# A change to a kernel

A Trainium2 kernel in raw Bass. Each change is traced through the code before it is run; then its result is given, and at the end why.

## The inputs

From the reference program:

~~~python
D_MODEL = 1024
BATCH = 1
SEQ = 256
DEPTH = 2
CTX_LEN = 256
GRID_W = 64
N_MIXERS = 2
N_HGRN = (DEPTH + 1) // 2
N_MAMBA = DEPTH // 2
EPS = 1e-6
HG_HEADS = 8
HG_KDIM = 128
HG_VDIM = D_MODEL // HG_HEADS
HG_KEY = HG_HEADS * HG_KDIM
HG_CHUNK = 16
HG_IN = 3 * HG_KEY + 2 * D_MODEL
HG_SPLITS = [HG_KEY, HG_KEY + D_MODEL, 2 * HG_KEY + D_MODEL, 3 * HG_KEY + D_MODEL]
MB_EXPAND = 2
MB_INNER = MB_EXPAND * D_MODEL
MB_HEADDIM = 64
MB_HEADS = MB_INNER // MB_HEADDIM
MB_GROUPS = 8
MB_HPG = MB_HEADS // MB_GROUPS
MB_STATE = 128
MB_GN = MB_GROUPS * MB_STATE
MB_CONV = 3
MB_CONV_CH = MB_INNER + 2 * MB_GN
MB_CHUNK = 64
MB_IN = MB_INNER + MB_CONV_CH + 2 * MB_HEADS
D_FF = 2816
kernel_name = 'hybrid_hgrn2_mamba2_prefix_dit'
_drawn_inputs = setup_inputs
def setup_inputs(seed: int = 0) -> dict:
    key = jax.random.key(seed)
    ks = jax.random.split(key, 24)
    nrm = lambda k, shape, s: jax.random.normal(k, shape, jnp.float32) * s
    D = D_MODEL
    dt0 = jnp.exp(jax.random.uniform(ks[15], (N_MAMBA, 2, MB_HEADS), jnp.float32)
                  * (math.log(0.1) - math.log(0.001)) + math.log(0.001))
    return {
        'x': nrm(ks[0], (BATCH, SEQ, D), 1.0),
        'c': nrm(ks[1], (BATCH, D), 1.0),
        'ctx': nrm(ks[2], (BATCH, CTX_LEN, D), 1.0),
        'c_ctx': nrm(ks[3], (D,), 1.0),
        'ada_w': nrm(ks[4], (DEPTH, D, 6 * D), D ** -0.5),
        'ada_b': nrm(ks[5], (DEPTH, 6 * D), 0.02),
        'pre_norm': 1.0 + nrm(ks[6], (DEPTH, 2, D), 0.05),
        'post_norm': 1.0 + nrm(ks[7], (DEPTH, 2, D), 0.05),
        'hg_w_in': nrm(ks[8], (N_HGRN, D, HG_IN), D ** -0.5),
        'hg_w_out': nrm(ks[9], (N_HGRN, D, D), D ** -0.5),
        'hg_norm': 1.0 + nrm(ks[10], (N_HGRN, D), 0.05),
        'hg_lb_logits': nrm(ks[11], (2, N_HGRN + 1, HG_KEY), 0.5),
        'mb_w_in': nrm(ks[12], (N_MAMBA, D, MB_IN), D ** -0.5),
        'mb_conv_w': nrm(ks[13], (N_MAMBA, MB_CONV, MB_CONV_CH), MB_CONV ** -0.5),
        'mb_conv_b': nrm(ks[14], (N_MAMBA, MB_CONV_CH), 0.02),
        'mb_dt_bias': dt0 + jnp.log(-jnp.expm1(-dt0)),
        'mb_a_log': jnp.log(jax.random.uniform(ks[16], (N_MAMBA, 2, MB_HEADS), jnp.float32, 1.0, 16.0)),
        'mb_d': 1.0 + nrm(ks[17], (N_MAMBA, MB_HEADS), 0.1),
        'mb_norm': 1.0 + nrm(ks[18], (N_MAMBA, MB_INNER), 0.05),
        'mb_w_out': nrm(ks[19], (N_MAMBA, MB_INNER, D), MB_INNER ** -0.5),
        'ffn_w_up': nrm(ks[20], (DEPTH, D, 2 * D_FF), D ** -0.5),
        'ffn_conv_w': nrm(ks[21], (DEPTH, 3, 3, D_FF), 1.0 / 3.0),
        'ffn_conv_b': nrm(ks[22], (DEPTH, D_FF), 0.02),
        'ffn_w_down': nrm(ks[23], (DEPTH, D_FF, D), D_FF ** -0.5),
    }
def setup_inputs(seed=0):
    import zlib
    import numpy as np
    out = dict(_drawn_inputs(seed))
    spreads = {}
    factors = {'mb_conv_b': 6.017, 'mb_d': 19.395, 'ffn_conv_b': 5.205}
    for name, (base, spread) in spreads.items():
        noise = np.random.default_rng([zlib.crc32(name.encode()), seed]).standard_normal(out[name].shape)
        drawn = base * np.exp(spread * noise) if base else spread * noise
        out[name] = jnp.asarray(drawn.astype(out[name].dtype))
    for name, factor in factors.items():
        out[name] = (out[name] * factor).astype(out[name].dtype)
    return out
~~~

## The kernel

This version passes the check below. Parts that the changes do not touch are left out, as marked.

~~~python
from contextlib import ExitStack
import concourse.bass as bass
from concourse import mybir
F32 = mybir.dt.float32
F32R = mybir.dt.float32r
U32 = mybir.dt.uint32
ALU = mybir.AluOpType
ACT = mybir.ActivationFunctionType
P = 128
D = 1024
SEQ = 256
T = 2 * SEQ
KT = D // P
# ... lines 14 to 21 left out
MB_GROUPS = 8
# ... lines 23 to 38 left out
    def wait(self, n=None):
# ... lines 40 to 60 left out
        before = (self.total, dict(self.count))
# ... lines 62 to 73 left out
    def empty(self, ins, by, key):
        self.read[by] += 1
        assert self.by[key] == (by, self.read[by]), key
        ins.then_inc(self.freed[by], 1)
    def wait_emptied(self, eng, key):
        by, n = self.by[key]
        eng.wait_ge(self.freed[by], n)
    def bank(self, key):
        return self.index[key][1]
# ... lines 83 to 86 left out
    def wait_ready(self, eng, key):
        eng.wait_ge(self.ready, self.index[key][0])
# ... lines 89 to 93 left out
    at, out = 0, {}
# ... lines 95 to 98 left out
PROWS, NPROWS = rows(("c", 8), ("c_ctx", 8), ("ada_b", 96), ("pre", 32), ("post", 32), ("hg_norm", 8),
                     ("lb", 32), ("mb_cw", 96), ("mb_cb", 32), ("mb_norm", 16), ("ff_cb", 44), ("ff_cw", 396))
PSLOTS = -(-NPROWS // P)
def program(nc, a, out):
# ... lines 103 to 111 left out
    yT = sb(ctx, "yT", [P, KT, T])
    hh = sb(ctx, "hh", [P, KT, T], F32R)
    hl = sb(ctx, "hl", [P, KT, T], F32R)
# ... lines 115 to 135 left out
    bank = [ctx.enter_context(nc.psum_tensor(f"bank{i}", [P, 512], F32)) for i in range(8)]
    xrow = yT[:, :, :].rearrange("p a b -> p (a b)").rearrange("p (t c) -> p t c", t=4)
# ... lines 138 to 213 left out
    psum_ready = sem("psum_ready")
    plan = PsumPlan(psum_ready, {"act": sem("psum_freed_by_act"), "dve": sem("psum_freed_by_dve")})
# ... lines 216 to 245 left out
    for h in range(HEADS + 2):
        p = h - 1
        G, S = h < HEADS, 0 <= p < HEADS
# ... lines 249 to 320 left out
    def mkey(key, by):
        plan.add(key, 3 + ring["s"] % 4, by)
        ring["s"] += 1
    GROUPS = MB_GROUPS
    for g in range(GROUPS + 2):
        p, q = g - 1, g - 2
        G, S, Q = g < GROUPS, 0 <= p < GROUPS, q >= 0
        if G:
            gkey(("xs", g, 0), "dve")
        if g == 0:
            plan.add(("dt",), 3, "dve")
        if S:
            mkey(("tx", p, 0), "act")
            mkey(("tx", p, 1), "act")
            mkey(("tb", p), "act")
            mkey(("cb", p), "dve")
        if g == 1:
            mkey(("am", LATE + 7), "act")
            mkey(("tk", 0), "dve")
            mkey(("tk", 1), "dve")
            mkey(("cd",), "dve")
        if G:
            gkey(("xs", g, 1), "dve")
        if S:
            mkey(("row", p, 0, 0), "dve")
            mkey(("row", p, 0, 1), "dve")
        if g == 1:
            mkey(("at", LATE + 7), "dve")
        if G:
            gkey(("b", g), "dve")
        if g == MB_GROUPS:
            mkey(("am", LATE + 8), "act")
        if S:
            mkey(("st", p, 0), "dve")
            mkey(("st", p, 1), "dve")
            mkey(("row", p, 1, 0), "dve")
            mkey(("row", p, 1, 1), "dve")
        if g == 0:
            plan.add(("at", LATE + 5), 6, "dve")
            plan.add(("c", g), 7, "dve")
            plan.add(("at", LATE + 6), 5, "dve")
        elif G:
            gkey(("c", g), "dve")
        if g == MB_GROUPS + 1:
            plan.add(("am", LATE + 9), 6, "act")
        if Q:
            mkey(("yt", q), "act")
        if S:
            mkey(("off", p, 0), "dve")
            mkey(("off", p, 1), "dve")
        if g == MB_GROUPS:
            mkey(("at", LATE + 8), "dve")
        if G:
            gkey(("z", g), "act")
        if S:
            plan.add(("dg", p), 7, "dve")
    for m in range(KT):
        plan.add(("y", 1, m), m % 3, "act")
        if m == 1:
            plan.add(("at", LATE + 9), 6, "dve")
            plan.add(("am", LATE + 10), 3, "act")
        if m == 3:
            plan.add(("at", LATE + 10), 3, "dve")
    plan_sums(1, 0, (4, 5))
    plan.add(("am", LATE + 11), 6, "act")
    plan_ffn(1)
    plan.add(("ss", 1, 1), 7, "act")
    for half in range(2):
        for t in range(2):
            plan.add(("out", t, half), 2 * t + half, "dve")
    subs, done_at, lo_of, at = [], [], [], {}
    lo_count = {"dve": 0, "pool": 0}
    def sub(key, n, c, src, done, by="dve"):
        at[key] = len(subs)
        lo_count[by] += 1
        subs.append((n, c, src))
        done_at.append(plan.index[done][0] if isinstance(done, tuple) else done)
        lo_of.append((by, lo_count[by]))
    def cols(w, k0, nk, c0, c):
        return w[k0 * P:(k0 + nk) * P, c0:c0 + c].rearrange("(k p) c -> p k c", p=P)
    w_in = a["hg_w_in"][0]
    for h in range(HEADS):
        for name, c0 in (("v", D), ("g", 4 * D), ("q", 0)):
            sub((name, h), SUB, P, cols(w_in, 0, KT, c0 + h * P, P), (name, h))
        for d in range(2):
            sub(("f", h, d), SUB, P, cols(w_in, 0, KT, (2 + d) * D + h * P, P), ("f", h, d))
    for m in range(KT):
        sub(("y", 0, m), SUB, P, cols(a["hg_w_out"][0], 0, KT, m * P, P), ("y", 0, m))
    def by_vector(l, half, c, part):
        return l == 1 and part == 0 and c % 2 == 0 and (half == 1 or c >= 6)
    def plan_ffn_subs(l):
# ... lines 412 to 425 left out
    C0, DT0 = B0 + MB_GROUPS * P, B0 + 2 * MB_GROUPS * P
    sub(("dt",), 512, 64, cols(m_in, 0, KT, DT0, 64), ("dt",))
    for g in range(MB_GROUPS):
        for i in range(2):
            sub(("xs", g, i), SUB, P, cols(m_in, 0, KT, XS0 + (2 * g + i) * P, P), ("xs", g, i))
# ... lines 431 to 460 left out
    hf_ready, hh_ready, hl_ready = sem("hf_ready"), sem("hh_ready"), sem("hl_ready")
    yl_ready = sem("yl_ready")
# ... lines 463 to 486 left out
    act_step, dve_step, pool_step = sem("act_step"), sem("dve_step"), sem("pool_step")
    ss_prev = {}
    N_PDMA = [0]
    pgroups = [("c", a["c"].rearrange("b (n q) -> (b n) q", q=P)),
# ... lines 491 to 498 left out
               ("mb_norm", a["mb_norm"].rearrange("l (n q) -> (l n) q", q=P)),
# ... lines 500 to 529 left out
    def prm(name, i, n=1):
        r = PROWS[name] + i
        return pv[:, r:r + n]
# ... lines 533 to 592 left out
        after = {at["up", 0, 0, 0, 0] + 12: (LATE + 5,), at["down", 0, 1, 0, 0] + 7: (LATE + 6,), at["z", 0, 0]: (LATE + 7,),
                 at["z", 2, 0]: (LATE + 8,), at["m", 3, 1]: (LATE + 9, LATE + 10), at["m", 4, 1]: (LATE + 11,)}
# ... lines 595 to 605 left out
    def _(pool):
        step = Steps(pool, pool_step)
# ... lines 608 to 621 left out
        step(pool.affine_select(out=maskf[:, 0, :], in_=maskf[:, 0, :], compare_op=ALU.is_ge, fill=0.0, base=0,
                                pattern=[[1, P]], channel_multiplier=-1))
        step(pool.affine_select(out=maskf[:, 1, :], in_=maskf[:, 1, :], compare_op=ALU.is_ge, fill=0.0, base=0,
                                pattern=[[-1, P]], channel_multiplier=1))
        step.wait()
        pool.tensor_copy(mask[:, :, :], maskf[:, :, :]).then_inc(consts, 1)
        def part(n, i=0):
            size = subs[n][0]
            pool.wait_ge(w_hi, i * 4 + (n + 1))
            pool.tensor_tensor(slot(wlp, n, 0, size), wraw[:, n % SLOTS, 0:size], slot(whp, n, 0, size).bitcast(F32),
                               ALU.subtract).then_inc(w_lo["pool"], 1)
        def split_rest(l, w):
            for half in range(2):
# ... lines 635 to 642 left out
                def low(i, c):
                    pool.wait_ge(fh_ready, i * 2 + (t0 + c + 1))
                    pool.tensor_tensor(fl[:, bass.ds(i * 2 + c, 1), 0:w], prod[:, c % 2, 0:w].unsqueeze(1),
                                       fh[:, bass.ds(i * 2 + c, 1), 0:w].bitcast(F32), ALU.subtract).then_inc(fl_ready, 1)
# ... lines 647 to 664 left out
                        add_square(3, m, w)
        def y_low(n, ks):
            for k in ks:
                pool.wait_ge(hh_ready, (2 * n + 1) * KT + n * KT + k + 1)
                pool.tensor_tensor(hl[:, k, :], yT[:, k, :], hh[:, k, :].bitcast(F32), ALU.subtract).then_inc(yl_ready, 1)
        def add_square(n, m, w):
            if 1 <= m < KT - 1:
                pool.wait_ge(sq_ready, KT * n + m + 1)
                if m > 1:
                    pool.wait_ge(sq_added, adds_ahead(n) + m - 1)
                pool.tensor_tensor(sq[:, m % 2, 0:w], sq[:, m % 2, 0:w], sq[:, 1 - m % 2, 0:w], ALU.add).then_inc(sq_added, 1)
        def norm_low(i, n):
            hh0 = (2, 3, 5)[i] * KT
            for k in range(KT):
                pool.wait_ge(hh_ready, hh0 + k + 1)
                pool.tensor_tensor(hl[:, k, 0:n], tmp[:, k % 2, 0:n], hh[:, k, 0:n].bitcast(F32), ALU.subtract).then_inc(hl_ready, 1)
        pool.wait_ge(ke_ready, 2 * HEADS)
        y_low(0, range(2, KT - 1))
        norm_low(0, T)
        split_rest(0, T)
        norm_low(1, T)
        pool.wait_ge(x_new, KT + 1)
        step(pool.memset(tri[:, :], 1.0))
        step.wait()
        step(pool.affine_select(out=tri[:, :], in_=tri[:, :], compare_op=ALU.is_ge, fill=0.0, base=-1,
                                pattern=[[-1, P]], channel_multiplier=1))
        step.wait()
        pool.tensor_copy(past[:, :], tri[:, :]).then_inc(tri_ready, 1)
        hd = lambda x, n: x.rearrange("p t (j c) -> p t j c", c=HD)
        pool.wait_ge(dt_dve, 5)
        for g in range(MB_GROUPS):
            plan.wait_emptied(pool, ("tx", g, 1))
            if g >= 1:
                plan.wait_ready(pool, ("dg", g - 1))
                pool.wait_ge(off_done, g)
            for d in range(2):
                r = slice(32 * d + 4 * g, 32 * d + 4 * g + 4)
                scale = lambda w, t0, n: w[:, t0:t0 + n, r].unsqueeze(3).to_broadcast([P, n, 4, HD])
                pool.tensor_tensor(hd(wx[d][:, 0:2, :], 2), hd(xtok[:, 2:4, :], 2), scale(wtk, 2, 2), ALU.mult)\
                    .then_inc(scaled_ready, 1)
                pool.tensor_tensor(hd(wx[d][:, 2:3, :], 1), hd(xtok[:, d:d + 1, :], 1), scale(wtk, d, 1), ALU.mult)\
                    .then_inc(scaled_ready, 1)
# ... lines 707 to 713 stand in the diff
    def _(act):
        step = Steps(act, act_step)
        sqx, sqy = [0], [0]
        def split_hi(n, i=0, per=0, piece=None):
            size = subs[n][0]
            act.wait_ge(w_landed[n % SLOTS], i * 16 + 16 * (n // SLOTS + 1))
            if piece is not None:
                act.wait_ge(first_piece, piece)
            elif n >= SLOTS:
                act.wait_ge(psum_ready, i * per + done_at[n - SLOTS])
            act.activation(slot(whp, n, 0, size), wraw[:, n % SLOTS, 0:size], ACT.Copy).then_inc(w_hi, 1)
        def square(m, src, n, y=False):
            if m >= 2:
                user, ahead = (sq_added, adds_ahead(sqy[0])) if y else (sq_used, sqx[0] * (KT - 1))
                if y and sqy[0] == 0 and m == KT - 1:
                    act.wait_ge(both_ready, HEADS)
                else:
                    act.wait_ge(user, ahead + m - 1)
            last = y and sqy[0] == 0 and m == KT - 1
            act.activation(sq_last if last else sq[:, m % 2, 0:n], src, ACT.Square).then_inc(sq_ready, 1)
            if m == KT - 1:
                (sqy if y else sqx)[0] += 1
        hf = [0]
        def rsqrt(key, n, dim, keep=None, square=None, hold=None):
            plan.wait_ready(act, key)
            ins = act.activation(rstd[:, 0:n], bank[plan.bank(key)][:, 0:n], ACT.Ln, scale=1.0 / dim, bias=eps[:, 0:1])
            if keep is None:
                plan.empty(ins, "act", key)
                plan.wait_emptied(act, key)
            else:
                step(ins)
                step.wait()
            ins = act.activation(rstd[:, 0:n], rstd[:, 0:n], ACT.Exp, scale=-0.5)
            ins.then_inc(rstd_ready, 1)
            if square is not None:
                act.wait_ge(rstd_ready, square)
                act.activation(rsq[:, 0:n], rstd[:, 0:n], ACT.Square).then_inc(rsq_ready, 1)
                plan.wait_free(act, hold)
                act.activation(bank[plan.bank(hold)][:, 0:n], rstd[:, 0:n], ACT.Copy).then_inc(rb_ready, 1)
            if keep is not None:
                plan.empty(act.activation(keep[:, 0:n], bank[plan.bank(key)][:, 0:n], ACT.Copy), "act", key)
        def second_rsqrt(i, n):
# ... lines 756 to 761 left out
        def shift_high(i, l, s, n=T):
            for m in range(KT):
# ... lines 764 to 775 left out
                act.activation(hh[:, m, 0:n], t[:, 0:n], ACT.Copy).then_inc(hh_ready, 1)
        def h_high(n=T, ms=range(KT)):
            for m in ms:
                hf[0] += 1
                act.wait_ge(hf_ready, hf[0])
                act.activation(hh[:, m, 0:n], tmp[:, m % 2, 0:n], ACT.Copy).then_inc(hh_ready, 1)
# ... lines 782 to 836 left out
        def gate_exps(h, d):
# ... lines 838 to 846 left out
            if end:
                y_high((0,), "ot")
            split_hi(5 * h + 7 + d)
            if end:
                y_high((1,), "ot")
# ... lines 852 to 889 left out
        def y_high(ks, key):
            for k in ks:
                plan.wait_emptied(act, (key, k))
                act.activation(hh[:, k, :], yT[:, k, :], ACT.Copy).then_inc(hh_ready, 1)
        for h in range(HEADS):
            p = h - 1
            S = p >= 0
# ... lines 897 to 930 left out
        y_high(range(2, KT - 2), "ot")
        ada_rows(LATE + 1)
        ke_rows(HEADS - 1, 1)
        y_high((KT - 2,), "ot")
        head_square(HEADS - 1)
        head_rsqrt(HEADS - 1)
        y_high((KT - 1,), "ot")
        ada_rows(LATE + 2)
        for m in range(KT):
# ... lines 940 to 943 left out
            plan.empty(act.activation(yT[:, m, :], bank[plan.bank(key)][:, :], ACT.Copy), "act", key)
            plan.wait_emptied(act, key)
            square(m, yT[:, m, :], T, y=True)
            if 4 <= m < KT - 1:
                split_hi(at[key] + SLOTS)
        def ffn_act(l, n, next_subs):
            silu_table()
            for half in range(2):
# ... lines 952 to 998 left out
                if half == 0:
                    r0, reads = ffp[l, half, "down"]
                    def down_tile(i, c, j0=0):
                        act.wait_ge(psum_ready, i * 2 + (r0 + c + 1))
                        act.activation(yT[:, bass.ds(i * 2 + c, 1), 0:n], bank[4 + c % 2][:, 0:n].unsqueeze(1), ACT.Copy)\
# ... lines 1004 to 1015 left out
                else:
                    exp_ln_tables()
                    for m in range(KT):
# ... lines 1019 to 1022 left out
                        square(m, yT[:, m, 0:n], n, y=True)
                        if l == 1:
                            if m >= 2:
                                act.wait_ge(gy_used, m - 1)
                            act.activation(conv[:, m % 2, 0:n], yT[:, m, 0:n], ACT.Copy, scale=gsc[:, 1, 1, m, 0:1])\
# ... lines 1028 to 1051 left out
        def centre(g, i, key, dst, n, tile):
            plan.wait_ready(act, key)
            act.activation(dst, bank[plan.bank(key)][:, 0:n], ACT.Identity, scale=prm("mb_cw", 32 + tile),
                           bias=prm("mb_cb", tile)).then_inc(centre_ready, 1)
# ... lines 1056 to 1075 left out
        for g in range(MB_GROUPS + 2):
            p, q = g - 1, g - 2
            G, S, Q = g < MB_GROUPS, 0 <= p < MB_GROUPS, q >= 0
# ... lines 1079 to 1099 left out
            if g == MB_GROUPS:
                plan.wait_ready(act, ("z", g - 1))
                y_high(range(1), "yt")
            if g == MB_GROUPS + 1:
                y_high((KT - 2,), "yt")
            if G:
                if S:
                    plan.wait_ready(act, ("tx", p, 0))
                centre(g, 0, ("xs", g, 0), xf[:, 0, :], T, 2 * g)
                split_hi(at["z", g, 0])
            if g == 1:
                ada_rows(LATE + 7)
            if Q:
                act.wait_ge(yg_ready, q + 1)
                act.activation(sq[:, 0, :], yg[:, :], ACT.Square).then_inc(ygsq_ready, 1)
            if G:
                centre(g, 1, ("xs", g, 1), xf[:, 1, :], T, 2 * g + 1)
                split_hi(at["z", g, 1])
            if g == 0:
                split_hi(at["z", g, 0] + 2)
                dt_rates()
            if g == 1:
                dt_exps()
            if g == MB_GROUPS:
                y_high(range(1, KT - 2), "yt")
            if Q:
                act.wait_ge(ygms_ready, q + 1)
                step(act.activation(msq[:, 1, :], msq[:, 0, :], ACT.Ln, scale=1.0 / 256, bias=eps[:, 0:1]))
                step.wait()
                act.activation(msq[:, 1, :], msq[:, 1, :], ACT.Exp, scale=-0.5).then_inc(ygr_ready, 1)
            if G:
                centre(g, 2, ("b", g), bf[:, g % 2, :], T, 16 + g)
                if g:
                    split_hi(at["z", g, 0] + 2)
            if g == MB_GROUPS:
                ada_rows(LATE + 8)
            if S:
                for d in range(2):
                    key = ("st", p, d)
                    plan.wait_ready(act, key)
                    if p >= 1:
                        plan.wait_ready(act, ("off", p - 1, 1))
                    act.activation(hs[:, d, :], bank[plan.bank(key)][:, 0:256], ACT.Copy).then_inc(hs_ready, 1)
                decays(p, 0)
                decays(p, 1)
            if G:
                centre(g, 3, ("c", g), cf[:, g % 2, :], SEQ, 24 + g)
                split_hi(at["z", g, 0] + 3)
            if g == MB_GROUPS + 1:
                ada_rows(LATE + 9)
# ... lines 1150 to 1160 stand in the diff
                for key, dst in ((("xs", g, 0), xf[:, 0, :]), (("xs", g, 1), xf[:, 1, :]), (("b", g), bf[:, g % 2, :]),
                                 (("c", g), cf[:, g % 2, :])):
                    plan.wait_emptied(act, key)
                    act.activation(dst, dst, ACT.Silu).then_inc(conv_silu, 1)
                key = ("z", g)
                plan.wait_ready(act, key)
                plan.empty(act.activation(sz[:, g % 2, :, :], bank[plan.bank(key)][:, :].rearrange("p (t c) -> p t c", c=256),
# ... lines 1168 to 1174 stand in the diff
                for j in range(2):
                    split_hi(at["m", m, j] + SLOTS)
            plan.wait_ready(act, key)
            plan.empty(act.activation(yT[:, m, 0:SEQ], bank[plan.bank(key)][:, 0:SEQ], ACT.Copy), "act", key)
            plan.wait_emptied(act, key)
            square(m, yT[:, m, 0:SEQ], SEQ, y=True)
            if 1 <= m < KT - 1:
                for j in range(2):
                    split_hi(at["m", m, j] + SLOTS)
            if m == 1:
                ada_rows(LATE + 10)
        split_hi(at["m", KT - 1, 0] + SLOTS)
        rsqrt(("ss", 1, 0), SEQ, D, square=6, hold=("r", 1, 0))
        split_hi(at["m", KT - 1, 1] + SLOTS)
        ada_rows(LATE + 11)
        second_rsqrt(2, SEQ)
        shift_high(2, 1, 1, SEQ)
        ffn_act(1, SEQ, False)
        key = ("ss", 1, 1)
        plan.wait_ready(act, key)
        plan.empty(act.activation(rstd[:, 0:2], bank[7][:, 0:2], ACT.Ln, scale=1.0 / D, bias=eps[:, 0:1]), "act", key)
        plan.wait_emptied(act, key)
        act.activation(rstd[:, 0:2], rstd[:, 0:2], ACT.Exp, scale=-0.5).then_inc(rstd_ready, 1)
    @block.vector
    def _(dve):
        step = Steps(dve, dve_step)
        V = dve
        def split_lo(n, i=0, lo=0, hi=None):
            size = subs[n][0]
            hi = size if hi is None else hi
            if lo == 0:
                dve.wait_ge(w_hi, i * 4 + (n + 1))
            s = n % SLOTS
            ins = dve.tensor_tensor(slot(wlp, n, lo, hi), wraw[:, s, lo:hi], slot(whp, n, lo, hi).bitcast(F32), ALU.subtract)
            if hi == size:
                ins.then_inc(w_lo["dve"], 1)
        def ada_add(n):
            key = ("at", n)
            plan.wait_ready(dve, key)
            src = bank[plan.bank(key)][:, :].rearrange("p (c j b) -> p c j b", c=4, j=4)[:, :, :, 0:2]
            step.wait()
            plan.empty(V.tensor_reduce(ared[:, :, :], src.rearrange("p c j b -> p c b j"), mybir.AxisListType.X, ALU.add),
# ... lines 1217 to 1220 left out
            step(V.tensor_tensor(dst, ared[:, :, :], prm("ada_b", j, 4).unsqueeze(2).to_broadcast([P, 4, 2]), ALU.add))
# ... lines 1222 to 1224 left out
        def norm_scales(l, s, ks=slice(0, KT)):
            w = prm("pre", (2 * l + s) * KT, KT)[:, ks].unsqueeze(2).to_broadcast([P, ks.stop - ks.start, 2])
# ... lines 1227 to 1230 left out
        def gate_scales(l, s):
            w = prm("post", (2 * l + s) * KT, KT).unsqueeze(2).to_broadcast([P, KT, 2])
# ... lines 1233 to 1235 left out
        def products(i, l, s, m, n):
# ... lines 1237 to 1241 left out
            for b in range(n // SEQ):
                r = slice(b * SEQ, (b + 1) * SEQ)
                ins = V.scalar_tensor_tensor(out=Bm[:, r], in0=yT[:, m, r], scalar=gsc[:, l, s, m, b:b + 1],
# ... lines 1245 to 1249 left out
            A, S = a_sums[i], sq_last if i == 0 and m == KT - 1 else sq[:, m % 2, :]
# ... lines 1251 to 1269 left out
        def variance(l, s, n, early):
            split_lo(early)
# ... lines 1272 to 1287 left out
        def add_and_norm(l, s, n, rows, weight=None):
# ... lines 1289 to 1292 left out
            def turn(m):
                ins = V.tensor_tensor(bank[6][:, at6(m):at6(m) + n], yT[:, m, 0:n], bank[plan.bank(first)][:, 0:n], ALU.mult)
# ... lines 1295 to 1302 left out
            for m in range(KT):
# ... lines 1304 to 1329 left out
                if m == 1 and weight is not None:
                    split_lo(weight)
            hhn[0] += KT
        xn, rn, norms = [0], [0], [0]
        def modulated(l, s, n=T, ms=range(KT)):
# ... lines 1335 to 1339 left out
            for m in range(ms[0], ms[-1] + 2):
# ... lines 1341 to 1351 left out
                if m > ms[0]:
                    k = m - 1
                    dve.wait_ge(hh_ready, hhn[0] + k + 1)
                    V.tensor_tensor(hl[:, k, 0:n], tmp[:, k % 2, 0:n], hh[:, k, 0:n].bitcast(F32),
                                    ALU.subtract).then_inc(hl_ready, 1)
# ... lines 1357 to 1384 left out
        for j in range(3):
            split_lo(j)
# ... lines 1387 to 1396 left out
        split_lo(3)
# ... lines 1398 to 1400 left out
        lg = prm("lb", 0, 32).rearrange("p (d i k) -> p d i k", d=2, i=2)
        step(V.tensor_tensor(lbt[:, 2, :, :], lg[:, :, 0, :], lg[:, :, 1, :], ALU.max))
        step.wait()
        step(V.tensor_tensor(lbt[:, 0, :, :], lg[:, :, 0, :], lbt[:, 2, :, :], ALU.subtract))
        V.tensor_tensor(lbt[:, 1, :, :], lg[:, :, 1, :], lbt[:, 2, :, :], ALU.subtract).then_inc(lb_step, 1)
# ... lines 1406 to 1441 left out
        def y_low(k):
            dve.wait_ge(hh_ready, KT + k + 1)
            V.tensor_tensor(hl[:, k, :], yT[:, k, :], hh[:, k, :].bitcast(F32), ALU.subtract).then_inc(yl_ready, 1)
# ... lines 1445 to 1453 left out
        def head_out(r):
            key = ("ot", r)
            plan.wait_ready(dve, key)
            ins = V.scalar_tensor_tensor(out=yT[:, r, :], in0=bank[plan.bank(key)][:, :], scalar=prm("hg_norm", r),
# ... lines 1458 to 1463 left out
        def gate_products(h, d):
# ... lines 1465 to 1474 left out
            if end:
                y_low(0)
# ... lines 1477 to 1482 left out
            if end:
                y_low(1)
# ... lines 1485 to 1496 left out
            small = step(V.tensor_tensor(s[:, 2, :], C[:, last::CH], C[:, mid::CH], ALU.subtract))
            V.tensor_tensor(ch(B), ch(C), ch(C)[:, :, mid:mid + 1].to_broadcast([P, NCH, CH]), ALU.subtract).then_inc(d_ready, 1)
            step.wait(small)
            step(V.tensor_tensor(s[:, 1, :], s[:, 0, :], s[:, 2, :], ALU.subtract))
# ... lines 1501 to 1505 left out
            V.tensor_tensor(tiles(s[:, 2, :]), tiles(s[:, 0, :])[:, :, end:end + 1].to_broadcast([P, 4, 4]), tiles(s[:, 1, :]),
                            ALU.subtract)
            V.tensor_tensor(tiles(s[:, 3, :]), tiles(s[:, 1, :]), tiles(s[:, 0, :])[:, :, half_end:half_end + 1].to_broadcast([P, 4, 4]),
                            ALU.subtract)
            step(V.tensor_tensor(pairs(s[:, 4, :]), pairs(s[:, 1, :]), pairs(s[:, 0, :])[:, :, first:first + 1].to_broadcast([P, 8, 2]),
                                 ALU.subtract))
# ... lines 1512 to 1514 left out
            if h < HEADS - 1:
                split_lo(5 * h + 6 + d)
            elif d == 0:
                split_lo(5 * h + 7)
# ... lines 1519 to 1538 left out
        for h in range(HEADS):
            p = h - 1
            S = p >= 0
# ... lines 1542 to 1545 left out
            if h:
                split_lo(5 * h + 3)
# ... lines 1548 to 1557 left out
            split_lo(5 * h + 4)
# ... lines 1559 to 1562 left out
            split_lo(5 * h + 5)
            if h == HEADS - 1:
                split_lo(5 * h + 6)
# ... lines 1566 to 1570 left out
        split_lo(at["y", 0, 3])
# ... lines 1572 to 1580 left out
        y_low(KT - 1)
# ... lines 1582 to 1586 left out
        split_lo(at["y", 0, 4])
        u0 = at["up", 0, 0, 0, 0]
        for m, pieces in enumerate(((at["y", 0, 5],), (at["y", 0, 6],), (at["y", 0, 7],), (), (u0,), (u0 + 1,), (u0 + 2,), ())):
            plan.wait_emptied(dve, ("y", 0, m))
            products(0, 0, 0, m, T)
            for w in pieces:
                split_lo(w)
# ... lines 1594 to 1613 left out
        def ffn_dve(l, n, next_subs):
            tp = taps(l, n)
            for half in range(2):
# ... lines 1617 to 1623 left out
                def tile(i, c, first=False):
                    u = c % 2
                    up = 2 * c if half == 0 and c in (2, 3) else 2 * u
                    if first and half == 0 and l == 0:
                        split_lo(u0 + 4)
# ... lines 1629 to 1640 left out
                def quarter(n, i, c, j):
                    lo, copied = 256 * j, 2 * (c // 2 + 1) + (2 * ((FH[0] - 6) // 2) if half else -4)
                    dve.wait_ge(hi_copied, i * 2 + copied)
                    ins = dve.tensor_tensor(slot(wlp, n, lo, lo + 256), wraw[:, n % SLOTS, lo:lo + 256],
                                            bank[6 + j // 2][:, lo % 512:lo % 512 + 256], ALU.subtract)
# ... lines 1646 to 1666 left out
                if half == 0:
                    with dve.Fori(0, KT // 2 - 1) as i:
                        for j in range(4):
                            split_lo(d0 + 4 + j, i)
# ... lines 1671 to 1673 left out
                    else:
# ... lines 1675 to 1677 left out
                        split_lo(d0 + 2 * KT)
                else:
                    for m in range(KT):
                        if m < KT - 2 and l == 0:
                            for j in range(2):
                                split_lo(d0 + 2 * m + 4 + j)
# ... lines 1684 to 1687 left out
                        plan.empty(V.tensor_tensor(yT[:, m, 0:n], bank[plan.bank(key)][:, 0:n], yT[:, m, 0:n], ALU.add),
                                   "dve", key)
                        plan.wait_emptied(dve, key)
                        if m < KT - 2 and l == 1:
                            for j in range(2):
                                split_lo(d0 + 2 * m + 4 + j)
                        if l == 0:
                            products(1, 0, 1, m, n)
                            if m == 0:
                                norm_scales(1, 0)
                        if m == KT - 2 and next_subs:
                            for j in range(2):
                                split_lo(d0 + 2 * m + 4 + j)
        psum_freed_dve = plan.freed["dve"]
        ffn_dve(0, T, True)
        variance(0, 1, T, at["b", 0] - 1)
        add_and_norm(0, 1, T, LATE + 5, at["b", 0])
        u, e, w = dtw[:, 0, :], dtw[:, 1, :], dtw[:, 2, :]
        def dt_bias():
            key = ("dt",)
            plan.wait_ready(dve, key)
            dve.wait_ge(mbs_landed, 64)
            plan.empty(V.tensor_scalar(u, bank[plan.bank(key)][0:64, :], mbs[:, 0:1], None, ALU.add), "dve", key)
            plan.wait_emptied(dve, key)
            V.scalar_tensor_tensor(out=e, in0=u, scalar=-1.0, in1=u, op0=ALU.mult, op1=ALU.min).then_inc(dt_dve, 1)
        def dt_rest():
            dve.wait_ge(dt_act, 1)
            step(V.tensor_scalar(w, e, 1.0, None, ALU.add))
            step.wait()
            V.scalar_tensor_tensor(out=e, in0=w, scalar=1.0, in1=e, op0=ALU.subtract, op1=ALU.subtract).then_inc(dt_dve, 1)
        def dt_steps():
            dve.wait_ge(dt_act, 3)
            step(V.tensor_tensor(w, w, e, ALU.subtract))
            step.wait()
            step(V.scalar_tensor_tensor(out=dtf[:, :], in0=u, scalar=0.0, in1=w, op0=ALU.max, op1=ALU.add))
            step.wait()
            step(V.tensor_scalar(e, dtf[:, :], acol[:, 0:1], -1.0, ALU.mult, ALU.mult))
        def dt_sums():
            step.wait()
            ends = []
            for d in range(2):
                r = slice(32 * d, 32 * d + 32)
                for lo, hi in ((0, P), (P, SEQ), (SEQ, T)):
                    c = slice(lo, hi) if d == 0 else slice(hi - 1, lo - 1 if lo else None, -1)
                    ins = V.tensor_tensor_scan(atf[r, c], ones[r, 0:1].to_broadcast([32, hi - lo]), dtw[r, 1, c], 0.0,
                                               ALU.mult, ALU.add)
                    if (d, lo) != (1, SEQ):
# ... lines 1735 to 1740 stand in the diff
            for r in (slice(0, 64), slice(64, P)):
                V.tensor_copy(identr[r, :], ident[0:64, 0:64])
            step(V.tensor_copy(ahl[0:64, :], atf[:, 0:SEQ]))
            step.wait()
            step(V.tensor_tensor(ahl[64:P, :], atf[:, 0:SEQ], ahl[0:64, :].bitcast(F32), ALU.subtract))
        def dt_diagonals():
            dve.wait_ge(dt_act, 5)
            step(V.tensor_scalar(dg[:, 0:64], ident[0:64, 0:64], acol[:, 1:2], None, ALU.mult))
            V.tensor_scalar(dg[:, 64:96], ident[0:64, 0:32], mbs[:, 2:3], None, ALU.mult).then_inc(dt_dve, 1)
        def dt_by_token():
            key = ("tk", 0)
            plan.wait_ready(dve, key)
            b = bank[plan.bank(key)][:, :].rearrange("p (i t r) -> p i t r", i=2, r=64)
            V.tensor_copy(dtk[:, :, :], b[:, 0, :, :])
            plan.empty(V.tensor_copy(wtk[:, :, :], b[:, 1, :, :]), "dve", key)
            plan.wait_emptied(dve, key)
            V.tensor_scalar(lnd[:, :, :], dtk[:, 0:2, :], 2.0 ** -126, None, ALU.max)
            key = ("tk", 1)
            plan.wait_ready(dve, key)
            plan.empty(V.tensor_copy(atk[:, :, :], bank[plan.bank(key)][:, 0:P].rearrange("p (t r) -> p t r", r=64)), "dve", key)
            key = ("cd",)
            plan.wait_ready(dve, key)
            plan.wait_emptied(dve, ("tk", 1))
            ins = V.tensor_copy(bc[:, :], bank[plan.bank(key)][:, 0:96])
            plan.empty(ins, "dve", key)
            dve.wait_ge(dt_act, 6)
            V.tensor_tensor(wtk[:, :, :], wtk[:, :, :], dtk[:, :, :], ALU.mult).then_inc(dt_dve, 1)
            dve.wait_ge(dt_act, 8)
            step(V.tensor_tensor(ats[:, :, :], atk[:, :, :], lnd[:, :, :], ALU.subtract))
        def conv_taps(g, i, key, dst, n, tile):
            dve.wait_ge(centre_ready, 4 * g + i + 1)
            b, t = n // SEQ, bank[plan.bank(key)][:, 0:n].rearrange("p (b t) -> p b t", t=SEQ)
            o = dst.rearrange("p (b t) -> p b t", t=SEQ)
            step(V.scalar_tensor_tensor(out=o[:, :, 1:SEQ], in0=t[:, :, 0:SEQ - 1], scalar=prm("mb_cw", tile),
                                        in1=o[:, :, 1:SEQ], op0=ALU.mult, op1=ALU.add))
            step.wait()
            plan.empty(V.scalar_tensor_tensor(out=o[:, :, 0:SEQ - 1], in0=t[:, :, 1:SEQ], scalar=prm("mb_cw", 64 + tile),
                                              in1=o[:, :, 0:SEQ - 1], op0=ALU.mult, op1=ALU.add), "dve", key)
        def segments(p, d, i):
            key = ("row", p, d, i)
            plan.wait_ready(dve, key)
# ... lines 1782 to 1784 left out
            plan.empty(V.tensor_tensor(wd[d][i][:, :, :, :], bank[plan.bank(key)][:, :].rearrange("p (j t l) -> p j t l", j=2, t=2),
                                       ats[:, :, r:r + 2].rearrange("p t j -> p j t").unsqueeze(3).to_broadcast([P, 2, 2, P]),
                                       ALU.subtract), "dve", key)
# ... lines 1788 to 1797 left out
        for g in range(MB_GROUPS + 2):
            p, q = g - 1, g - 2
            G, S, Q = g < MB_GROUPS, 0 <= p < MB_GROUPS, q >= 0
            if g == 0:
                split_lo(at["c", 0])
            if g == 1:
                dt_diagonals()
            if Q:
# ... lines 1806 to 1808 left out
                if q >= 1:
                    plan.wait_ready(dve, ("yt", q - 1))
# ... lines 1811 to 1815 left out
            if G:
                conv_taps(g, 0, ("xs", g, 0), xf[:, 0, :], T, 2 * g)
                split_lo(at["z", g, 0])
                if g == 0:
                    split_lo(at["z", g, 1])
# ... lines 1821 to 1843 left out
            if G:
                conv_taps(g, 1, ("xs", g, 1), xf[:, 1, :], T, 2 * g + 1)
                if g == 0:
                    split_lo(at["z", g, 0] + 2)
                    dt_rest()
                    dt_steps()
                else:
                    split_lo(at["z", g, 1])
            if S:
                segments(p, 0, 0)
                segments(p, 0, 1)
            if Q:
                dve.wait_ge(ygsq_ready, q + 1)
                V.tensor_reduce(msq[:, 0, :], sq[:, 0, :].rearrange("p (t c) -> p t c", t=2), mybir.AxisListType.X, ALU.add)\
                    .then_inc(ygms_ready, 1)
            if Q:
                dve.wait_ge(ygr_ready, q + 1)
                V.tensor_tensor(yg[:, :].rearrange("p (t c) -> p t c", t=2), yg[:, :].rearrange("p (t c) -> p t c", t=2),
                                msq[:, 1, :].unsqueeze(2).to_broadcast([P, 2, 256]), ALU.mult).then_inc(yn_ready, 1)
            if g == 1:
                ada_add(LATE + 7)
            if G:
                conv_taps(g, 2, ("b", g), bf[:, g % 2, :], T, 16 + g)
                if g:
                    split_lo(at["z", g, 0] + 2)
            if S:
                for d in range(2):
                    key = ("st", p, d)
                    dve.wait_ge(hs_ready, 2 * p + d + 1)
                    r = slice(32 * d + 4 * p, 32 * d + 4 * p + 4)
                    step(V.tensor_tensor(h1[:, d, :].rearrange("p (j c) -> p j c", c=HD), hs[:, d, :].rearrange("p (j c) -> p j c", c=HD),
                                         bc[:, r].unsqueeze(2).to_broadcast([P, 4, HD]), ALU.mult))
                    step.wait()
                    plan.empty(V.tensor_tensor(h1[:, d, :], bank[plan.bank(key)][:, 256:512], h1[:, d, :], ALU.add), "dve", key)
                for i in range(2):
                    segments(p, 1, i)
                    join(p, i)
                for i in range(2):
                    weights(p, i)
            if g == 0:
                ada_add(LATE + 5)
            if G:
                conv_taps(g, 3, ("c", g), cf[:, g % 2, :], SEQ, 24 + g)
# ... lines 1887 to 1893 stand in the diff
                    plan.wait_ready(dve, key)
                    if p == 0 and d == 0:
                        dve.wait_ge(dt_act, 7)
                    r = slice(32 * d + 4 * p, 32 * d + 4 * p + 4)
                    plan.empty(V.tensor_tensor(heads(ysum[:, d, :]), heads(bank[plan.bank(key)][:, :]),
                                               eik[:, :, r].unsqueeze(3).to_broadcast([P, 2, 4, HD]), ALU.mult), "dve", key)
                plan.wait_emptied(dve, ("off", p, 1))
                step(V.tensor_tensor(ysum[:, 0, :], ysum[:, 0, :], ysum[:, 1, :], ALU.add))
                dve.wait_ge(scaled_ready, 5 * p + 5)
                step.wait()
                V.tensor_tensor(ysum[:, 0, :], ysum[:, 0, :], skip[:, :, :].rearrange("p t c -> p (t c)"), ALU.add)\
                    .then_inc(off_done, 1)
            if g == MB_GROUPS:
                ada_add(LATE + 8)
            if G:
# ... lines 1909 to 1915 stand in the diff
            if m == 0:
                for j in range(2):
                    split_lo(at["m", 2, 0] + j)
            plan.wait_emptied(dve, ("y", 1, m))
            products(2, 1, 0, m, SEQ)
            for j in range(2):
                if 1 <= m < KT - 1:
                    split_lo(at["m", 2, 0] + 2 * m + j)
            if m == 2:
                ada_add(LATE + 9)
                step.wait()
                norm_scales(1, 1)
            if m == 4:
                ada_add(LATE + 10)
        variance(1, 0, SEQ, at["up", 1, 0, 1, 0])
        add_and_norm(1, 0, SEQ, LATE + 11, at["up", 1, 0, 1, 1])
        ffn_dve(1, SEQ, False)
        dve.wait_ge(rstd_ready, rn[0] + 1)
        plan.wait_emptied(dve, ("xr", 1, 1))
        for half in range(2):
            for t in range(2):
                key = ("out", t, half)
                plan.wait_ready(dve, key)
                o = rows_out[:, t, half * 512:half * 512 + 512]
                plan.empty(V.scalar_tensor_tensor(out=o, in0=bank[plan.bank(key)][:, :], scalar=rstd[:, t:t + 1], in1=o,
                                                  op0=ALU.mult, op1=ALU.add), "dve", key)
    @block.tensor
    def _(pe):
        def gemm(dst, w, hi, lo, nk, k0=0, need=None):
            skip = dict(skip_group_check=True) if k0 else {}
            for k in range(k0, nk):
                if need is not None:
                    need(k)
                W, L = w(whp, k), w(wlp, k)
                pe.matmul(dst, W, hi(k), start=(k == 0), stop=False, **skip)
                pe.matmul(dst, W, lo(k), start=False, stop=False, **skip)
                ins = pe.matmul(dst, L, hi(k), start=False, stop=(k == nk - 1), **skip)
            return ins
        def gemm_ks(dst, w, hi, lo, nk, ks, need):
            for k in ks:
                need(k)
                W, L = w(whp, k), w(wlp, k)
                pe.matmul(dst, W, hi(k), start=(k == 0), stop=False, skip_group_check=True)
# ... lines 1959 to 1980 left out
        def act_tiles(n=T):
            return (lambda k: hh[:, k, 0:n]), (lambda k: hl[:, k, 0:n])
# ... lines 1983 to 1986 left out
        def project(key, n=T, k0=0):
# ... lines 1988 to 2034 left out
        key = ("ss", "pre", 0, 0)
# ... lines 2036 to 2114 left out
        for key in (("v", 0), ("g", 0), ("q", 0)):
# ... lines 2116 to 2131 left out
        def early(n, products, ks, hi, lo, tile):
            for k in ks:
                pe.wait_ge(yl_ready, n * KT + k // tile + 1)
# ... lines 2135 to 2144 left out
        for h in range(HEADS):
            p = h - 1
            S = p >= 0
# ... lines 2148 to 2201 left out
        pe.wait_ge(yl_ready, KT)
# ... lines 2203 to 2276 left out
        def ffn_pe(l, n, hl_count):
# ... lines 2278 to 2280 left out
            for half in range(2):
# ... lines 2282 to 2361 left out
                else:
                    if l == 1:
                        x_rows(0, 0)
                    for m in range(2, KT):
                        need_sub(d0 + 2 * m)
                        key = ("fy", l, m)
                        if l == 0 and m == KT - 1:
# ... lines 2369 to 2372 left out
                            stay_busy(2, BUSY[1], at["xs", 0, 0])
# ... lines 2374 to 2392 left out
        first = (("xs", 0, 0), ("dt",), ("xs", 0, 1), ("b", 0))
        need_sub(at[("b", 0)] - 1)
        for key in first:
# ... lines 2396 to 2430 left out
        y_tiles = (lambda k: flat(hh)[:, k * SEQ:(k + 1) * SEQ]), (lambda k: flat(hl)[:, k * SEQ:(k + 1) * SEQ])
# ... lines 2432 to 2436 left out
        for g in range(MB_GROUPS + 2):
            p, q = g - 1, g - 2
            G, S, Q = g < MB_GROUPS, 0 <= p < MB_GROUPS, q >= 0
            if G and g:
                project(("xs", g, 0))
# ... lines 2442 to 2453 left out
            if g == 1:
                ada_block(LATE + 7)
                key = ("xs", g, 1)
# ... lines 2457 to 2464 left out
            if G and g:
                project(("xs", g, 1), k0=KT - 1 if g == 1 else 0)
# ... lines 2467 to 2473 left out
            if g == MB_GROUPS:
# ... lines 2475 to 2487 left out
            if g == MB_GROUPS:
# ... lines 2489 to 2495 left out
            if Q:
# ... lines 2497 to 2499 left out
                key = ("yt", q)
# ... lines 2501 to 2517 left out
            if G:
# ... lines 2519 to 2522 left out
                for t in range(2):
                    dst, r = bank[plan.bank(key)][:, t * 256:(t + 1) * 256], slice(t * P, (t + 1) * P)
                    for k in range(KT):
                        pe.matmul(dst, hh[:, k, r], w(whp, k), start=(k == 0), stop=False)
                        pe.matmul(dst, hl[:, k, r], w(whp, k), start=False, stop=False)
                        ins = pe.matmul(dst, hh[:, k, r], w(wlp, k), start=False, stop=(k == KT - 1))
                plan.done(ins, key)
            if g == MB_GROUPS:
# ... lines 2531 to 2545 left out
        pe.wait_ge(yl_ready, 2 * KT)
# ... lines 2547 to 2567 left out
INPUTS = ["x", "c", "ctx", "c_ctx", "ada_w", "ada_b", "pre_norm", "post_norm", "hg_w_in", "hg_w_out", "hg_norm",
          "hg_lb_logits", "mb_w_in", "mb_conv_w", "mb_conv_b", "mb_dt_bias", "mb_a_log", "mb_d", "mb_norm", "mb_w_out",
# ... lines 2570 to 2585 left out
~~~

## The check

Each version is built for the chip and then run in the instruction-level simulator with its race detector on. The run must end, and the outputs must be finite and agree with the reference within bounds. A version can fail by a data race, a semaphore race, a deadlock, NaN or inf, wrong values, a read of memory that it has not written, or a refusal by the build. The simulator fills memory that was never written with NaN and refuses most reads of bytes that still belong to an earlier tile.

## Change 1, to the kernel above

~~~diff
--- before.py
+++ after.py
@@ -707,7 +707,7 @@
             pool.wait_ge(skc_ready, g + 1)
             pool.tensor_tensor(hd(skip[:, :, :], 2), hd(xtok[:, 0:2, :], 2),
                                skc[:, :, :].unsqueeze(3).to_broadcast([P, 2, 4, HD]), ALU.mult).then_inc(scaled_ready, 1)
-        y_low(1, range(KT))
+        y_low(1, range(KT - 1))
         norm_low(2, SEQ)
         split_rest(1, SEQ)
     @block.scalar
@@ -1150,11 +1150,13 @@
             if Q:
                 key = ("yt", q)
                 plan.wait_ready(act, key)
-                yk = yT[:, :, :].rearrange("p a b -> p (a b)")
+                yk = (hh if q == MB_GROUPS - 1 else yT)[:, :, :].rearrange("p a b -> p (a b)")
                 for f in range(2):
                     k = 2 * q + f
                     ins = act.activation(yk[:, k * 256:(k + 1) * 256], bank[plan.bank(key)][:, f * 256:(f + 1) * 256],
                                          ACT.Copy, scale=prm("mb_norm", k))
+                    if q == MB_GROUPS - 1 and f == 0:
+                        ins.then_inc(hh_ready, 1)
                 plan.empty(ins, "act", key)
             if G:
                 silu_table()
@@ -1168,7 +1170,6 @@
                                           ACT.Silu), "act", key)
                 for j in range(2):
                     split_hi(at["z", g, 0] + 4 + j)
-        y_high((KT - 1,), "yt")
         for m in range(KT):
             key = ("y", 1, m)
             if m == 0:
@@ -1735,6 +1736,7 @@
                         step(ins)
                     ends.append((r, slice(lo, hi), hi - 1 if d == 0 else lo))
             ins.then_inc(dt_dve, 1)
+            split_lo(at["xs", 1, 1])
             dve.wait_ge(dt_dve, 3)
             for r, c, last in ends:
                 step(V.tensor_scalar(elf[r, c], atf[r, c], -1.0, atf[r, last:last + 1], ALU.mult, ALU.add))
@@ -1887,7 +1889,8 @@
                 if g == 0:
                     ada_add(LATE + 6)
                     dt_sums()
-                split_lo(at["z", g, 0] + 3)
+                else:
+                    split_lo(at["z", g, 0] + 3)
             if S:
                 for d in range(2):
                     key = ("off", p, d)
@@ -1909,7 +1912,15 @@
                 for j in range(2):
                     split_lo(at["z", g, 0] + 4 + j)
         hhn[0] += KT
+        key, k = ("yt", MB_GROUPS - 1), KT - 1
+        plan.wait_ready(dve, key)
+        for f in range(2):
+            ins = V.tensor_scalar(yT[:, k, f * 256:(f + 1) * 256], bank[plan.bank(key)][:, f * 256:(f + 1) * 256],
+                                  prm("mb_norm", 2 * k + f), None, ALU.mult)
+        step(ins)
+        plan.wait_emptied(dve, key)
         step.wait()
+        V.tensor_tensor(hl[:, k, :], yT[:, k, :], hh[:, k, :].bitcast(F32), ALU.subtract).then_inc(yl_ready, 1)
         gate_scales(1, 0)
         step.wait()
         for m in range(KT):
~~~

### Trace

**Step 1. The hunks.**
- Pool: `y_low(1, range(KT - 1))` drops k=7, which is one write of `hl[:, 7, :]`, one `yl_ready` increment and one `hh_ready` wait.
- Act, ("yt", q): for q=7 the destination is `hh` (F32R) instead of `yT`, columns 3584..4095. The f=0 copy also increments `hh_ready`.
- Act: `y_high((KT - 1,), "yt")` is removed.
- DVE `dt_sums`: `split_lo(at["xs", 1, 1])` is added (`w_hi`, `wlp`, `w_lo["dve"]`).
- DVE loop: `split_lo(at["z", g, 0] + 3)` is skipped for g=0.
- DVE after the loop: two `tensor_scalar` reads of the ("yt", 7) bank into `yT[:, 7, :]`, then `hl[:, 7, :]` with `yl_ready` +1.

**Step 2. Is the moved `split_lo` the same sub?** The offsets after ("z", g, 0) run: +0 and ("z", g, 1), then +2, +3, +4, +5. Six subs per group fit z0, z1, xs0, xs1, b, c if the pair of z subs of group g is followed by `("xs", g+1, 0)` and `("xs", g+1, 1)`. That makes `at["z", 0, 0] + 3` equal `at["xs", 1, 1]`. The lines that order the subs are left out. On that reading, the call moves from after `dt_sums()` into it, with no other `split_lo` in between, so the `w_lo["dve"]` sequence is unchanged.

Can the earlier `dve.wait_ge(w_hi, n + 1)` block? Act issues `split_hi(at["z", 0, 0] + 3)` right after `centre(0, 3, ...)`. Its printed waits are `w_landed` and `psum_ready`. The DVE work now behind the wait is the `elf`, `identr` and `ahl` instructions. PE consumes these from g=1, after the g=0 results the sub slot depends on. `dt_dve` reaches 3 before the new wait. The printed lines form no cycle.

**Step 3. Counts.** `hh_ready`: the removed `y_high` gave +1 and the f=0 copy gives +1, so the total holds. Pool's wait for n=1 is `3*8 + 8 + k + 1` = 33+k. Act issues k=0 and k=1..5 at g=8, k=6 early in g=9, and the new increment later in g=9 as number 40. Pool's waits 33..39 are met by the same instructions as before. `yl_ready`: pool now gives 7 for n=1 and DVE gives 1, so `pe.wait_ge(yl_ready, 2 * KT)` still reaches 16.

**Step 4. Two engines increment `yl_ready`.** `early` waits on `n * KT + k // tile + 1`, which gives values 9 upward for n=1. The DVE increment is not ordered against pool's by any printed line. Pool's k=6 waits for `hh_ready >= 39`, and DVE's comes after ("yt", 7) is emptied.

Could a wait for 14 or 15 be met by the DVE increment instead of pool's? This depends on which `ks` PE passes to `early(1, ...)` and whether those waits precede `plan.done` of ("yt", 7). If they precede it, they precede the DVE increment. Those lines (2475 to 2545) are left out. The wait for 16 needs all increments and is unambiguous. This suspicion stays open on unseen lines.

**Step 5. Writing `hh` from act.** k = 14, 15 gives flat columns 3584..3839 and 3840..4095, which is `hh[:, 7, :]`, as `y_tiles` reads it (`flat(hh)[:, k * SEQ:(k + 1) * SEQ]`). An F32R destination of an `ACT.Copy` is already used in `y_high`, so the operand is legal on that engine.

Are earlier readers of `hh[:, 7]` finished? PE's last `z` matmuls of g=7 are covered by `plan.wait_ready(act, ("z", g - 1))` at g=8. `plan.wait_ready(act, ("yt", 7))` follows as well. The write-after-read is closed.

The f=0 copy carries `hh_ready` and the f=1 copy carries `freed["act"]`, so each has one increment. The count 40 now signals only half of the tile. PE's readers are gated by `yl_ready` = 16, which follows `plan.wait_emptied(dve, key)`, that is, the f=1 copy.

**Step 6. The `hl[:, 7, :]` subtraction.** It reads `yT[:, 7, :]`, written by the two `tensor_scalar`. `step(ins)` sits on the second and `step.wait()` precedes the read. It also reads `hh[:, 7, :]`, covered by `wait_emptied` on f=1. The f=0 copy precedes f=1 on the ScalarE queue, which the Trainium skill ("PSUM — Partial Sum Buffer") calls strict FIFO. It carries its own increment, which DVE does not wait on here.

The scalar `prm("mb_norm", 2*7 + f)` gives rows 14 and 15, the same as act's `k`. hi + lo therefore rebuilds the same product. One PSUM tensor input plus a pointer scalar is a legal DVE operand set. Values and initialisation close.

**Step 7. Who reads the ("yt", 7) bank, and when?** The plan has `mkey(("yt", q), "act")`, one bank among 3..6, with act as the sole emptier.

Act executes:
- `plan.wait_ready(act, key)`
- reads of `bank[...][:, 0:256]` and `[:, 256:512]` on all 128 partitions

DVE now executes:
- `plan.wait_ready(dve, key)`
- reads of the same two column ranges on all 128 partitions
- only afterwards, `plan.wait_emptied(dve, key)`

Both engines are released by the same `psum_ready` value. At g=9 DVE's last printed work in the loop is the `yn_ready` product, which the ("yt", 7) transposes presumably consume, so it sits at `wait_ready` when PE finishes. Act, after `ada_rows(LATE + 9)`, waits on the same value.

No wait on `freed["act"]` or `hh_ready` stands before the DVE reads, and act waits on nothing from DVE between its `wait_ready` and its copies. The same skill page states that a ScalarE read and a VectorE read of one bank and quadrant at once raise `PSUM_COLLISION`, reads against reads included, at the same or at disjoint columns, and that colliding reads return wrong data. The two streams are unordered on every schedule and start together: a PSUM bank conflict.

**Step 8. Reuse of that bank.** The slot counts as free when act's f=1 copy increments `freed["act"]`. `empty` is not called for the DVE reads. The next users among banks 3..6 are ("at", LATE+9) on bank 6, ("am", LATE+10) on bank 3, and `plan_sums(1, 0, (4, 5))`. PE's free wait covers act only. PE does wait for `yl_ready` = 16 first, and that increment follows `step.wait()` on the DVE reads. Writes issued after that line are ordered. The position of the early ("y", 1, m) matmuls is left out, but they use banks 0..2.

**Step 9. Later writes of `yT[:, 7]`.** Act writes `yT[:, m, 0:SEQ]` after `plan.wait_ready(act, ("y", 1, m))`. That result needs all k tiles, so it comes after `yl_ready` = 16 and after the DVE write and read. The removed `y_high` took with it only act's wait on its own `freed["act"]` count, which protected its read of `yT`, and that read is gone. Earlier readers of `yT[:, 7]` were covered for act's write at the same `wait_ready`, which DVE also makes.

**Step 10. Weighing.** The counts agree, the values agree, and no cycle appears in the printed lines. The unordered ScalarE and VectorE reads of the ("yt", 7) bank (step 7) are certain on every schedule, and they occur before the DVE `yl_ready` increment. The possible ambiguity on `yl_ready` (step 4) depends on unseen lines and comes later. The forecast is a failure by a PSUM bank conflict, reported as a data race.

Verdict before the run: it fails with a data race (chance of passing: 30 in 100).

### Result

The version failed with a data race.

~~~text
PsumBankConflict: PSUM bank conflict (core 0): Activation READ(bank5) and the earlier DVE READ(bank5) both use PSUM bank 5, partitions 0-31, and nothing orders them: the earlier instruction is DVE instruction #1371 and engine Activation is only synchronized with DVE instructions through #1369.
Prior Instruction I-6700 : DVE TensorScalarPtr out=[dt.float32@yT_set+3840:[[4096, 128], [1, 256]]] in=[dt.float32@bank5_set+256:[[512, 128], [1, 256]], dt.float32@pv_set+359:[[800, 128], [1, 1]]] op0=AluOpType.mult reverse0=False op1=AluOpType.bypass reverse1=False apply_transpose=False is_tensor_scalar_addr=False is_scalar_tensor_tensor=False is_tensor_tensor_scan=False negate_second_output=False  update:S[dve_step]++1
Current Instruction I-3203 : ACT Activation wait:S[psum_ready]>=393 out=[dt.float32r@hh_set+3584:[[4096, 128], [1, 256]]] in=[dt.float32@bank5_set:[[512, 128], [1, 256]], 0, dt.float32@pv_set+358:[[800, 128], [1, 1]], 0] func=ActivationFunctionType.Copy  update:S[hh_ready]++1
~~~

## Trying a fix

Step 7 found it: DVE #1371 reads bank5+256, Activation reads bank5, and Activation is ordered only through #1369. A repair that keeps both readers must order them; waiting for act's `freed` count before DVE reads suffices. Step 4's possible `yl_ready` ambiguity gets a wait too.

~~~diff
--- before.py
+++ after.py
@@ -1914,10 +1914,10 @@
         hhn[0] += KT
         key, k = ("yt", MB_GROUPS - 1), KT - 1
-        plan.wait_ready(dve, key)
+        plan.wait_emptied(dve, key)
         for f in range(2):
             ins = V.tensor_scalar(yT[:, k, f * 256:(f + 1) * 256], bank[plan.bank(key)][:, f * 256:(f + 1) * 256],
                                   prm("mb_norm", 2 * k + f), None, ALU.mult)
         step(ins)
-        plan.wait_emptied(dve, key)
+        dve.wait_ge(yl_ready, 2 * KT - 1)
         step.wait()
         V.tensor_tensor(hl[:, k, :], yT[:, k, :], hh[:, k, :].bitcast(F32), ALU.subtract).then_inc(yl_ready, 1)
~~~

Both DVE reads now follow both act reads. Bank 5 looks free to PE before DVE has read it, but its next use likely follows `yl_ready` at 16, which DVE raises last. Pool's fifteenth increment needs only act's k=6 copy, so the added wait should close no cycle. The left-out PE lines hold the remaining risk, and it is small. Chance of passing: 86 in 100.

The patched version passed the check.

The run confirms that DVE's reads of the ("yt", 7) bank are ordered behind act's; the patched version was not run on a chip. The first hunk cures the fault, and DVE still reads the bank to make `hl[:, 7, :]`. The `yl_ready` wait, a guard against a guess at left-out PE lines, may be surplus and was not tested alone. "needs only act's k=6 copy" is false: pool must also finish its group loop, with `pool.wait_ge(skc_ready, g + 1)`.

## Why change 1 failed

The Trainium skill, "PSUM — Partial Sum Buffer", gives the rule: two engines on one bank and quadrant at once collide, reads against reads and disjoint columns included. Before the change act was the sole printed reader of the ("yt", 7) tile, and pool made `hl[:, 7, :]` from SBUF. A chip would be harmed whenever the reads overlap (not run): that page reports status 1004 and wrong data for colliding readers.

The trace in hindsight. Step 7 decided it and named the real pair; its timing ("presumably consume", "start together") was a guess the finding did not need. The counts and columns of steps 3 and 5 hold. Step 2 rested on a guessed sub order; the patched version keeps that `split_lo` move and passed. Step 4 rested on left-out PE lines and stays undecided, since the patched version orders DVE's `yl_ready` increment behind pool's. Step 8's gap remains: act's release still frees the bank before DVE has read it. The pass fits that step's argument that `yl_ready` at 16 guards the reuse. Step 6's reliance on queue order for the f=0 `hh` write also remains, and the checker did not object.

To carry over. When a change makes a second engine read a PSUM bank and quadrant that another engine reads, check that a semaphore orders its reads against the first reader's: a shared wait on the producer does not, and ScalarE and VectorE reads of one bank and quadrant collide even at disjoint columns.
